# A change to a kernel

A Trainium2 kernel in Tile for eight cores. Each change is traced through the code before it is run; then its result is given, and at the end why.

## The inputs

From the reference program:

~~~python
D_MODEL = 2048
BATCH = 1
SEQ = 256
DEPTH = 1
MEM_LEN = 256
RWKV_HEADS = 16
RWKV_HEAD_DIM = 64
RWKV_WIDTH = RWKV_HEADS * RWKV_HEAD_DIM
ATT_Q_HEADS = 16
ATT_KV_HEADS = 4
ATT_HEAD_DIM = 64
ATT_WIDTH = ATT_Q_HEADS * ATT_HEAD_DIM
ATT_KV_WIDTH = ATT_KV_HEADS * ATT_HEAD_DIM
MIX_WIDTH = RWKV_WIDTH + ATT_WIDTH
WINDOW = 128
BLOCK = 128
DECAY_RANK = 96
ICLR_RANK = 96
VRES_RANK = 64
GATE_RANK = 256
GN_EPS = 64e-5
RWKV_COLS = 3 * RWKV_WIDTH + 2 * DECAY_RANK + 2 * ICLR_RANK + GATE_RANK
IN_COLS = RWKV_COLS + ATT_WIDTH + 2 * ATT_KV_WIDTH
N_BUCKETS = 32
MAX_DISTANCE = 128
XATT_HEADS = 4
XATT_HEAD_DIM = 128
XATT_WIDTH = XATT_HEADS * XATT_HEAD_DIM
N_GROUPS = 4
EXPERTS_PER_GROUP = 8
TOP_K = 2
D_EXPERT = 512
EPS = 1e-6
NEG_INF = -1e30
kernel_name = "hymba_rwkv7_swa_hmoe_encoder"
~~~

## The kernel

This version passes the check below. Parts that the changes do not touch are left out, as marked.

~~~python
import math
import ml_dtypes
import numpy as np
import concourse.bass as bass
from concourse import mybir
F = mybir.dt.float32
B = mybir.dt.bfloat16
A = mybir.ActivationFunctionType
ALU = mybir.AluOpType
AX = mybir.AxisListType.X
G8 = [list(range(8))]
LAM = math.exp(-0.5)
EPS = 1e-6
GN_EPS = 64e-5
T = 256
CAP = 64
ALL8 = ("core_a", "core_b", "hbm")
def input_shard_spec():
    last = {2: (None, ALL8), 3: (None, None, ALL8), 4: (None, None, None, ALL8)}
    return {
        "decay_w0": last[3], "decay_w2": last[4], "iclr_a0": last[3], "iclr_a2": last[4],
        "gate_w2": last[3], "k_k": last[2], "k_a": last[2], "r_k": last[2],
# ... lines 23 to 30 left out
def _t5_bucket(rel):
    nb, max_exact = 16, 8
    n = np.abs(rel)
    large = max_exact + (np.log(np.maximum(n, max_exact).astype(np.float32) / max_exact)
                         / math.log(128 / max_exact) * (nb - max_exact)).astype(np.int32)
    large = np.minimum(large, nb - 1)
    return np.where(rel > 0, nb, 0) + np.where(n < max_exact, n, large)
CONST_COLS = ["s0", "i0", "s1", "i1", "m2", "a2", "a4", "a8", "a16", "a32", "a64", "b2", "b4", "b8", "b16", "b32", "b64", "blk"]
def _constants():
    p, q = np.arange(128)[:, None], np.arange(128)[None, :]
    same = lambda m: (p // m) == (q // m)
    c = dict(s0=p < q, i0=p <= q, s1=p > q, i1=p >= q, m2=same(2), blk=same(64))
    for n in (2, 4, 8, 16, 32, 64):
# ... lines 44 to 56 left out
DBG = None
def kernel(tc, ins, outs):
    nc = tc.nc
    from contextlib import ExitStack
    with ExitStack() as st:
        _body(tc, nc, ins, outs[0], st)
def _body(tc, nc, ins, out, st):
    from contextlib import ExitStack
    V, S, P, PE, SY = nc.vector, nc.scalar, nc.gpsimd, nc.tensor, nc.sync
    def dbg(name, ap):
        if DBG is not None:
            d = nc.dram_tensor("dbg_" + name, list(ap.shape), ap.dtype)
            DBG[name] = "dbg_" + name
            SY.dma_start(out=d[tuple(slice(None) for _ in ap.shape)], in_=ap)
    pp = st.enter_context(tc.sbuf_pool(name="persist", bufs=1))
    m = st.enter_context(tc.sbuf_pool(name="mid", bufs=1))
    dram = st.enter_context(tc.tile_pool(name="dram", bufs=1, space=bass.MemoryType.DRAM))
    psp = st.enter_context(tc.psum_pool(name="psum", bufs=5))
    psb = st.enter_context(tc.psum_pool(name="psumb", bufs=3))
    def ps(shape=(128, 512), dt=F):
        return psp.tile(list(shape), dt, name="ps", tag="ps")
    def pb(shape=(128, 512), dt=F):
        return psb.tile(list(shape), dt, name="pb", tag="pb")
    def pt(shape, dt, name, pool=None, tag=None):
        return (pool or pp).tile(list(shape), dt, name=name, tag=tag or name)
    def mtile(shape, dt, name, tag=None):
        return m.tile(list(shape), dt, name=name, tag=tag or name)
# ... lines 84 to 89 left out
    S.add_instruction(mybir.InstLoadActFuncSet(name=nc.get_next_instruction_name(), act_func_set_id=6, ins=[], outs=[]))
    wg, wu, wd = ins["expert_w_gate"], ins["expert_w_up"], ins["expert_w_down"]
    W = {}
    W1N = 6
    SLOT = {}
    def load_w(pool, tag, kind, e, half, dma=True):
        t = pool.tile([128, 4096], B, name="w", tag=tag)
        src = {"g": wg, "u": wu, "d": wd}[kind][0, e, 0].rearrange("(p k) c -> p (k c)", p=128)
        def piece(i):
            return SY.dma_start(out=t[:, 512 * i:512 * i + 512], in_=src[:, half * 4096 + 512 * i:half * 4096 + 512 * i + 512])
        def gate(eng, ap, n0, n1):
            eng.tensor_copy(t[0:1, :].rearrange("p (n c) -> p n c", c=512)[:, n0:n1, 0], ap.broadcast_to((1, n1 - n0)))
        SLOT[kind, e, half] = (pool, tag)
        W[kind, e, half] = t[:].rearrange("p (k c) -> p k c", k=2 if kind == "d" else 8)
        if dma:
            for i in range(8):
                piece(i)
        return gate, piece
    def warm(n, lhsT, rhs):
        p_ = pb((lhsT.shape[-1], rhs.shape[-1]))
        for _ in range(n):
            PE.matmul(p_[:], lhsT, rhs, start=True, stop=True)
    chain = lambda: tc.high_priority(offset=100000)
    ep = tc.sbuf_pool(name="early", bufs=1)
    e = ep.__enter__()
    pid = SY.partition_id()
    LR = 3072
# ... lines 117 to 122 left out
    for t in range(2):
        SY.dma_start(out=xt[:, t, :], in_=ins["x"][0, t * 128:(t + 1) * 128, :])
    rows = lambda ap: ap.rearrange("o (n p) -> (o n) p", p=128)
    pid_a = S.partition_id()
    S.dma_start(out=rowA[0:16, :], in_=rows(ins["norm_mix"][:, :]))
    S.dma_start(out=rowA[16:17, 0:80], in_=ins["shift_prev"][0:1, bass.ds(pid_a * 80 + LR, 80)])
    S.dma_start(out=rowA[17:18, 0:80], in_=ins["shift_next"][0:1, bass.ds(pid_a * 80 + LR, 80)])
    cf = pt([80, 4], F, "cf", e)
    pid_p = P.partition_id()
    P.dma_start(out=cf[:], in_=d_coef[bass.ds(pid_p * 80, 80), :])
    rcol = {}
    nrow = [0]
    def loadrow(q, name, src, n=1):
        i = nrow[0]
        rcol[name] = i
        nrow[0] += n
        q.dma_start(out=rowB[i:i + n, :], in_=src)
# ... lines 140 to 155 left out
    def load_win(n, gate=None):
        parts = dict(specs)[n]
        tot = sum(x[1] for x in parts)
        t = e.tile([128, 16, tot], B, name="win_" + n)
        if gate is not None:
            P.tensor_copy(t[0:1, 0, 0:1], gate)
        o = 0
        for off, w in parts:
            SY.dma_start(out=t[:, :, o:o + w], in_=win[:, :, bass.ds(off, w)])
            o += w
        wcols[n] = t
# ... lines 167 to 182 left out
    EPSB, ZB, GNB, L2B, ONEB = dv[:, 9:10], dv[:, 10:11], dv[:, 11:12], dv[:, 12:13], dv[:, 13:14]
    cst = mtile([128, 128 * len(CONST_COLS)], B, "cst")
    SY.dma_start(out=cst[:], in_=d_packed[:, :])
    C = {n: cst[:, 128 * i:128 * (i + 1)] for i, n in enumerate(CONST_COLS)}
    C["ident"] = identb[:]
# ... lines 188 to 190 left out
    p_ = ps((128, 18), B)
    PE.transpose(p_[:], rowA[:], identb[0:18, 0:18])
    V.tensor_copy(vecA[:], p_[:])
    def vc(name, j=0, parts=slice(0, 128)):
        i = rcol[name] + j
        return vec[parts, i:i + 1]
    def c0(dst, a, b):
        V.tensor_tensor(dst, a, b, ALU.add)
        V.tensor_scalar(dst, dst, -1.0, 1.0, ALU.mult, ALU.add)
    c0(dv[0:80, 3:4], vecA[0:80, 16:17], vecA[0:80, 17:18])
    def rsqrt(dst, src, scale, bias, tmp, parts=slice(0, 128)):
        S.activation(tmp, src, A.Ln, bias=bias[parts], scale=scale)
        return S.activation(dst, tmp, A.Exp, bias=ZB[parts], scale=-0.5)
    def sigmoid_of_negexp(ap, parts=slice(0, 128)):
        S.activation(ap, ap, A.Ln, bias=ONEB[parts], scale=1.0)
        return S.activation(ap, ap, A.Exp, bias=ZB[parts], scale=-1.0)
# ... lines 207 to 219 left out
    P.dma_start(out=oh[:], in_=d_onehot[:, :])
    bmv = mtile([128, 3, 512], F, "bmv", "H7")
    P.dma_start(out=bmv[:, 2, :], in_=d_maskvec[:, :].broadcast_to((128, 512)))
    tb = mtile([32, 2], B, "tb")
    P.dma_start(out=tb[:], in_=ins["rel_bias_table"][:, :])
    sk_b = mtile([128, 2], B, "sk_b")
    P.dma_start(out=sk_b[:], in_=ins["att_sink"][:, :].broadcast_to((128, 2)))
# ... lines 227 to 230 left out
    P.dma_start(out=fnb_b[:], in_=ins["final_norm"][:].unsqueeze(0).broadcast_to((128, 256)))
    P.dma_start(out=rb_b[:, 0:4], in_=ins["router_coarse_b"][:, :].broadcast_to((128, 4)))
    P.dma_start(out=rb_b[:, 4:36], in_=ins["router_fine_b"][:, :, :].rearrange("o a b -> o (a b)").broadcast_to((128, 32)))
    P.dma_start(out=ohc[:], in_=d_eye8[bass.ds(pid_p, 1), :].broadcast_to((128, 8)))
# ... lines 235 to 237 left out
    class Hl(list):
        def at(self, k, a, t=slice(0, 256)):
            return self[k // 8][:, k % 8, a, t]
    def transposed_hilo(src, ncol, name, pt_, ngrp, alloc, sq):
# ... lines 242 to 248 left out
        for k4 in range(4):
# ... lines 250 to 255 left out
            if k4 % ngrp == ngrp - 1:
                for k in range(4):
                    for j in range(k4 - ngrp + 1, k4 + 1):
                        kk = j * 4 + k
                        last = S.activation(hl.at(kk, 0), banks[j][:, k, :], A.Copy, scale=ncol(kk))
                        V.scalar_tensor_tensor(hl.at(kk, 1), banks[j][:, k, :], ncol(kk), hl.at(kk, 0), ALU.mult, ALU.subtract)
        rsqrt(rstd[:], ss[:], 1.0 / 2048, EPSB, tmp[:])
        return hl, rstd
    def bcast_tok(rstd, name, pt_, pool):
        dg = pt([128, 2, 128], F, name + "_dg", pool)
        for t in range(2):
            V.tensor_scalar(dg[:, t, :], identf[:], rstd[:, t:t + 1], None, ALU.mult)
        p_ = pt_((128, 256))
        PE.matmul(p_[:], onesf[:], dg[:].rearrange("p a b -> p (a b)"), start=True, stop=True)
        r = pt([128, 256], F, name, pool)
        V.tensor_copy(r[:], p_[:])
        return r
# ... lines 273 to 288 left out
    def proj(n, w, pt_):
        p_ = pt_((128, 256))
        t = wcols[n]
        for n_ in range(16):
            k = (n_ % 4) * 4 + n_ // 4
            PE.matmul(p_[0:w], t[:, k, :], hl.at(k, 0), start=(n_ == 0), stop=False)
            last_mm[0] = PE.matmul(p_[0:w], t[:, k, :], hl.at(k, 1), start=False, stop=(n_ == 15))
        return p_
    rbcs = {}
    def padded(n, w, pt_):
        p_ = proj(n, w, pt_)
        u = pt([w, 258], F, "up_" + n, e)
        P.memset(u[:, 0:1], 0.0)
        P.memset(u[:, 257:258], 0.0)
        if "x" not in rbcs:
            rbcs["x"] = bcast_tok(rstd, "rbc", ps, e)
        V.tensor_tensor(u[:, 1:257], p_[0:w], rbcs["x"][0:w], ALU.mult)
        return u
    def shift(u, w, cc, mp, mn, o):
        V.tensor_scalar(o, u[:, 1:257], cc, None, ALU.mult)
        V.scalar_tensor_tensor(o, u[:, 0:256], mp, o, ALU.mult, ALU.add)
        return V.scalar_tensor_tensor(o, u[:, 2:258], mn, o, ALU.mult, ALU.add)
    def bcast(pairs):
        with tc.collective(replica_groups=G8, shared_outs=[o for o, _, _, _ in pairs], sems=len(pairs)) as cc:
            incs = []
            for (o, i, mode, pat), sem in zip(pairs, cc.sems):
                incs.append(cc.remote_dma_broadcast_einops(o, i, remote_sem=sem, **{mode: pat}))
            for (o, i, mode, pat), sem, inc in zip(pairs, cc.sems, incs):
                cc.wait_inc(sem, inc, acquire=[o])
    with chain():
        hl, rstd = transposed_hilo(xt, lambda k: vecA[:, k:k + 1], "x", ps, 4, lambda i: mtile([128, 8, 2, 256], B, "x_hl", f"E{2 + i}"), sq)
        mt = mtile([128, 2, 2048], B, "mt", "E0")
        for t in range(2):
            SY.dma_start(out=mt[:, t, :], in_=ins["mem"][0, t * 128:(t + 1) * 128, :])
        u = padded("lr", 80, ps)
        lr_mm = last_mm[0]
        s80 = slice(0, 80)
        sl = pt([80, 256], F, "s_lr", e)
        lr_shift = shift(u, 80, dv[0:80, 3:4], vecA[0:80, 16:17], vecA[0:80, 17:18], sl[:])
# ... lines 328 to 336 left out
        bcast([(lrg[:].rearrange("p r a b -> p r (a b)"), lrs[:].rearrange("p a b -> p (a b)"), "repeat", "R p f -> S p R f")])
    with tc.issue_after(lr_act.ins):
        sqm_ = mtile([128, 512], B, "sqm_")
        mss = mtile([128, 8], F, "mss")
# ... lines 341 to 348 left out
    load_win("kv", lrs[0:1, 1, 0:1])
    with chain(), tc.issue_after(lr_mm.ins), tc.issue_after(lrs_done.ins):
        uk = padded("k", 128, ps)
        with tc.issue_after(last_mm[0].ins):
            p_ = ps((128, 36), B)
            PE.transpose(p_[:], rowB[:], identb[0:36, 0:36])
# ... lines 355 to 364 left out
    with tc.issue_after(lrs_done.ins):
# ... lines 366 to 369 left out
        for h in range(2):
            p_ = pb()
            PE.matmul(p_[:], tb[:, h:h + 1].broadcast_to((32, 128)), oh[:], start=True, stop=True)
            bv = bmv[:, h, :]
            V.tensor_tensor(bv, p_[:], bmv[:, 2, :], ALU.add)
            dsc = dscs[h] = dram.tile([128, 512], F, name=f"dsc{h}")
            P.dma_start(out=dsc[:], in_=bv)
    wkv = mtile([128, 2, 16, 128], B, "wkv", "E1")
    wk, wv = wkv[:, 0], wkv[:, 1]
    for t in (wk, wv):
        P.tensor_copy(t[0:1, 0, 0:1], lrg[0:1, 0, 0, 0:1])
    SY.dma_start(out=wk, in_=ins["xatt_wk"][0].rearrange("(k p) c -> p k c", p=128))
    SY.dma_start(out=wv, in_=ins["xatt_wv"][0].rearrange("(k p) c -> p k c", p=128))
    wout = mtile([128, 16, 256], B, "wout", "H3")
    P.tensor_copy(wout[0:1, 0, 0:1], lrg[0:1, 0, 0, 0:1])
    SY.dma_start(out=wout[:], in_=ins["w_out"][0].rearrange("(k p) c -> p k c", p=128))
    SY.dma_start(out=xme[:], in_=ins["x"][0].rearrange("(t p) c -> p t c", p=128)[:, :, bass.ds(pid * 256, 256)])
    SY.dma_start(out=wq[:], in_=ins["xatt_wq"][0].rearrange("(k p) c -> p k c", p=128))
    SY.dma_start(out=wo[:], in_=ins["xatt_wo"][0].rearrange("(k p) c -> p k c", p=128))
    SY.dma_start(out=wr[:, :, 0:4], in_=ins["router_coarse_w"][0].rearrange("(k p) c -> p k c", p=128))
    SY.dma_start(out=wr[:, :, 4:36], in_=ins["router_fine_w"][0].rearrange("(k p) c -> p k c", p=128))
    fl = lambda t: t[:].rearrange("p a b -> p (a b)")
    with chain():
        def lowrank(name):
            p_ = ps((128, 256))
            seg = lmap[name]
            for j, (i, R) in enumerate(seg):
                for a in range(2):
                    last_mm[0] = PE.matmul(p_[:], lw[:, i, :], lrg[:, R, a, :], start=(j == 0 and a == 0), stop=(j == len(seg) - 1 and a == 1))
            return p_
        P0 = mtile([128, 3, 2, 256], F, "P0", "H0")
        P1 = mtile([128, 3, 2, 256], F, "P1", "H1")
        sig = P0[:, 0]
        X4 = P0[:, 1:3].rearrange("p z o t -> p (z o) t")
        aa, kd, bz = P1[:, 0], P1[:, 1], P1[:, 2]
        OA = mtile([128, 2, 256], F, "OA")
        OB = mtile([128, 2, 256], F, "OB")
        GB = mtile([128, 2, 256], F, "GB")
        kkr, kk2, kkn, kb = OA[:, 0], OA[:, 1], OB[:, 0], OB[:, 1]
        V.tensor_scalar(kkr, kc, vc("k_k"), None, ALU.mult)
        S.activation(kk2, kkr, A.Square, bias=ZB)
        p_kk = ps((128, 256))
        PE.matmul(p_kk[:], blkf[:], kk2, start=True, stop=True)
        V.tensor_scalar(kk2, p_kk[:], 1e-24, None, ALU.max)
        S.activation(kk2, kk2, A.Ln, bias=ZB, scale=float(2.0 ** 40))
        S.activation(kk2, kk2, A.Exp, bias=L2B, scale=-0.5)
        V.tensor_tensor(kkn, kkr, kk2, ALU.mult)
        kka = mtile([128, 2, 256], F, "kka")
        V.tensor_scalar(kka[:, 0, :], kc, vc("k_a"), None, ALU.mult)
        V.tensor_scalar(kka[:, 1, :], kc, dv[:, 8:9], None, ALU.mult)
        for z in range(2):
            S.activation(sig[:, z, :], lowrank(f"w{z}")[:], A.Exp, bias=dv[:, 4 + z:5 + z], scale=-1.0)
        sigmoid_of_negexp(sig)
        for z in range(2):
            S.activation(aa[:, z, :], lowrank(f"a{z}")[:], A.Exp, bias=dv[:, 6 + z:7 + z], scale=-1.0)
        with tc.issue_after(last_mm[0].ins):
            p_v = proj("v", 128, pb)
            p_q = proj("q", 128, pb)
            p_kv = proj("kv", 128, pb)
        sigmoid_of_negexp(aa)
        gg, bon = GB[:, 0], GB[:, 1]
        sig4 = sig.rearrange("p z (j t) -> p (z j) t", j=2)
        csv = P0[:, 1:3].rearrange("p z o (j t) -> p z o j t", j=2)
        cs4, csx4 = csv[:, :, 1], csv[:, :, 0]
        sigz = sig.rearrange("p z (j t) -> p z j t", j=2)
        for i in range(4):
            V.tensor_tensor_scan(cs4[:, i // 2, i % 2, :], onesf[:], sig4[:, i, :], 0.0, ALU.mult, ALU.add)
        cm = mtile([128, 4], F, "cm")
        tot = mtile([128, 4], F, "tot")
        z4 = lambda t_: t_.rearrange("p (z j) -> p z j", z=2)
        V.tensor_copy(z4(cm[:]), cs4[:, :, :, 63])
        V.tensor_copy(z4(tot[:]), cs4[:, :, :, 127])
        V.tensor_tensor(cs4, cs4, z4(cm[:]).unsqueeze(3).broadcast_to((128, 2, 2, 128)), ALU.subtract)
        V.tensor_tensor(csx4, cs4, sigz, ALU.subtract)
        ex = mtile([128, 6, 256], F, "ex", "H4")
        fx = lambda t_: t_.rearrange("p a b -> p (a b)")
        S.activation(fx(ex[:, 0:3, :]), fx(X4[:, 0:3, :]), A.Exp, bias=ZB, scale=-LAM)
        S.activation(fx(ex[:, 3:6, :]), fx(X4[:, 1:4, :]), A.Exp, bias=ZB, scale=LAM)
        EX = [(ex[:, 0, :], ex[:, 1, :], ex[:, 3, :]), (ex[:, 5, :], ex[:, 4, :], ex[:, 2, :])]
        ssc = mtile([128, 2], F, "ssc")
        t4 = mtile([128, 2], F, "t4")
        V.tensor_tensor(t4[:, 0:1], tot[:, 0:1], cm[:, 0:1], ALU.subtract)
        V.tensor_tensor(t4[:, 0:1], t4[:, 0:1], cm[:, 1:2], ALU.add)
        V.tensor_tensor(t4[:, 1:2], tot[:, 2:3], cm[:, 2:3], ALU.subtract)
        V.tensor_tensor(t4[:, 1:2], t4[:, 1:2], cm[:, 3:4], ALU.add)
        S.activation(ssc[:], t4[:], A.Exp, bias=ZB, scale=-LAM)
        ARBK = mtile([128, 2, 2, 2, 2, 128], F, "ARBK", "H2")
        AR, BK = ARBK[:, 0], ARBK[:, 1]
        j2 = lambda ap: ap.rearrange("p (j t) -> p j t", j=2)
        for z in range(2):
            P.tensor_tensor(kd[:, z, :], aa[:, z, :], kka[:, 0, :], ALU.mult)
            P.tensor_tensor(kd[:, z, :], kd[:, z, :], kka[:, 1, :], ALU.add)
            V.tensor_tensor(bz[:, z, :], aa[:, z, :], kkn, ALU.mult)
            V.scalar_tensor_tensor(AR[:, z, :, 0, :], j2(kkn), -1.0, j2(EX[z][0]), ALU.mult, ALU.mult)
            V.tensor_tensor(AR[:, z, :, 1, :], j2(rc), j2(EX[z][1]), ALU.mult)
            V.tensor_tensor(BK[:, z, :, 0, :], j2(bz[:, z, :]), j2(EX[z][2]), ALU.mult)
            bk_op = V.tensor_tensor(BK[:, z, :, 1, :], j2(kd[:, z, :]), j2(EX[z][2]), ALU.mult)
        kb_op = P.tensor_tensor(kb, kd[:, 0, :], kd[:, 1, :], ALU.add)
        V.scalar_tensor_tensor(kb, kb, vc("r_k"), rc, ALU.mult, ALU.mult)
        with tc.issue_after(kb_op.ins):
            for h in range(2):
                for qb in range(2):
                    P.dma_start(out=bias[:, h, qb, :], in_=bass.AP(tensor=dscs[h][:].tensor, offset=255 - 128 * qb, ap=[[511, 128], [1, 256]]))
        M3 = [mtile([128, 4, 3, 128], F, f"M3_{z}", f"H{z}") for z in range(2)]
        HL = mtile([128, 2, 8, 128], B, "HL")
        hi, lo = HL[:, 0], HL[:, 1]
        T3 = mtile([128, 3, 8, 128], B, "T3", "H4")
        TT, TM, Wt = T3[:, 0], T3[:, 1], T3[:, 2]
        def bmask(n, k=4):
            return C[n].unsqueeze(1).broadcast_to((128, k, 128))
        for z in range(2):
            s_, i_ = C[f"s{z}"], C[f"i{z}"]
            si = cst[:, 256 * z:256 * z + 256]
            for j in range(2):
                for h in range(2):
                    u_ = z * 4 + j * 2 + h
                    p_ = ps()
                    hs = slice(64 * h, 64 * h + 64)
                    rhs = AR[hs, z, j].rearrange("p a t -> p (a t)")
                    PE.matmul(p_[:, 0:256], BK[hs, z, j, 0, :], rhs, start=True, stop=True)
                    m3_mm = PE.matmul(p_[:, 256:512], BK[hs, z, j, 1, :], rhs, start=True, stop=True)
                    V.tensor_tensor(hi[:, u_, :], p_[:, 0:128], s_, ALU.mult)
                    V.tensor_tensor(M3[z][:, u_ % 4, 0, :], p_[:, 128:256], i_, ALU.mult)
                    m12 = M3[z][:, u_ % 4, 1:3, :].rearrange("p a t -> p (a t)")
                    m3_act = S.copy(m12, p_[:, 256:512])
                    P.tensor_tensor(m12, m12, si, ALU.mult)
                    V.tensor_tensor(lo[:, u_, :], p_[:, 0:128], hi[:, u_, :], ALU.subtract)
            us = slice(4 * z, 4 * z + 4)
            P.tensor_tensor(lo[:, us, :], lo[:, us, :], bmask(f"s{z}"), ALU.mult)
    uv = pt([128, 258], F, "up_v", e)
    P.memset(uv[:, 0:1], 0.0)
    P.memset(uv[:, 257:258], 0.0)
    V.tensor_tensor(uv[:, 1:257], p_v[:], rbcs["x"][:], ALU.mult)
    shift(uv, 128, dv[:, 2:3], vc("mup2"), vc("mun2"), vcn)
    V.tensor_tensor(qa, p_q[:], rbcs["x"][:], ALU.mult)
    V.tensor_tensor(kva, p_kv[:], rbcs["x"][:], ALU.mult)
    SY.dma_start(out=kdup[64:128, :], in_=kva[0:64, :])
    ep.__exit__(None, None, None)
    w1 = st.enter_context(tc.sbuf_pool(name="w1", bufs=W1N, reuse_waits="tile"))
    mT = w1.tile([128, 4096], B, name="mT", tag="w")[:].rearrange("p (k t) -> p k t", k=16)
    ORDER = [(kd_, ee, half) for half in range(2) for kd_, ee in (("g", 0), ("g", 1), ("u", 0), ("u", 1))]
    ORDER += [("d", 0, 0), ("d", 1, 0), ("d", 0, 1), ("d", 1, 1)]
    ORDER += [(kd_, ee, half) for kd_ in "gu" for half in range(2) for ee in (2, 3)] + [("d", ee, half) for half in range(2) for ee in (2, 3)]
    NRES = W1N + 11
    for x_ in ORDER[:W1N - 2]:
        load_w(w1, "w", *x_)
    with chain():
        def batch4(g, fn, n=128, dt=F):
            p_ = ps((128, 4, n), dt)
            for i in range(4):
                fn(p_[:, i, :], 4 * g + i)
            return p_
        for g in range(2):
            us = slice(4 * g, 4 * g + 4)
            V.tensor_tensor(TT[:, us, :], hi[:, us, :], bmask("m2"), ALU.mult)
            V.tensor_tensor(TT[:, us, :], TT[:, us, :], bmask("ident"), ALU.add)
            p_ = batch4(g, lambda o, u_: PE.transpose(o, TT[:, u_, :], C["ident"]), dt=B)
            S.copy(TM[:, us, :], p_[:])
        for s_ in (2, 4, 8, 16, 32, 64):
            nb = 64 // s_
            half = lambda ap, b: ap.rearrange("p (n two s) -> p n two s", two=2, s=s_)[:, :, b, :]
            for g in range(2):
                us = slice(4 * g, 4 * g + 4)
                mcol, tcol = (0, 1) if g == 0 else (1, 0)
                last = s_ == 64
                pa = batch4(g, lambda o, u_: PE.matmul(o, hi[:, u_, :], TM[:, u_, :], start=True, stop=True))
                V.tensor_tensor(Wt[:, us, :], pa[:], bmask(("a" if g == 0 else "b") + str(s_)), ALU.mult)
                def upT(o, u_):
                    PE.matmul(o, C["ident"], half(TT[:, u_, :], tcol), start=True, stop=False)
                    PE.matmul(o, Wt[:, u_, :], half(TT[:, u_, :], tcol), start=False, stop=True)
                def upM(o, u_):
                    PE.matmul(o, C["ident"], half(TM[:, u_, :], mcol), start=True, stop=False)
                    PE.matmul(o, TT[:, u_, :], half(Wt[:, u_, :], mcol), start=False, stop=True)
                ev = lambda t_, col: t_[:, us, :].rearrange("p u (n two s) -> p u n two s", two=2, s=s_)[:, :, :, col, :]
                pq = ps((128, 2, 4, 64))
                if not last:
                    for i in range(4):
                        upM(pq[:, 1, i, :], 4 * g + i)
                for i in range(4):
                    upT(pq[:, 0, i, :], 4 * g + i)
                if not last:
                    S.copy(ev(TM, mcol), pq[:, 1].rearrange("p u (n s) -> p u n s", s=s_))
                (V.tensor_copy if last and g else S.copy)(ev(TT, tcol), pq[:, 0].rearrange("p u (n s) -> p u n s", s=s_))
    whl = []
    mf = w1.tile([128, 4096], B, name="mf", tag="w")[:].bitcast(F).rearrange("p (k c) -> p k c", k=16)
    i0 = rcol["nmem"]
    for n_, w_ in enumerate((wk, wv)):
        hl_ = mtile([128, 2, 16, 128], B, f"whl{n_}", f"E{2 + n_}")
        whl.append(hl_)
        for q_ in range(8):
            ks = slice(2 * q_, 2 * q_ + 2)
            P.tensor_tensor(mf[:, ks, :], w_[:, ks, :], vec[:, i0 + 2 * q_:i0 + 2 * q_ + 2].unsqueeze(2).broadcast_to((128, 2, 128)), ALU.mult)
            P.tensor_copy(hl_[:, 0, ks, :], mf[:, ks, :])
            P.tensor_tensor(hl_[:, 1, ks, :], mf[:, ks, :], hl_[:, 0, ks, :], ALU.subtract)
    cen = mtile([128, 128], F, "cen", "sqm_")
    V.scalar_tensor_tensor(cen[:], blkf[:], -1.0 / 64, identf[:], ALU.mult, ALU.add)
    F5 = mtile([128, 2048], F, "F5", "H5")
    BKt = F5[:, 0:512].rearrange("p (a b c) -> p a b c", a=2, b=2)
    Vt = F5[:, 512:768].rearrange("p (j c) -> p j c", j=2)
    SA = F5[:, 768:1280].rearrange("p (u c) -> p u c", u=8)
    st1 = F5[:, 1280:1536].rearrange("p (z h c) -> p z h c", z=2, h=2)
    rf = [F5[:, 1536 + 256 * i:1792 + 256 * i].rearrange("p (u c) -> p u c", u=4) for i in range(2)]
    P.memset(st1, 0.0)
    with chain():
        p_ = ps((128, 2, 128))
        for j in range(2):
            PE.transpose(p_[:, j, :], vcn[:, j * 128:(j + 1) * 128], identf[:])
        S.copy(Vt, p_[:])
        p_ = ps((128, 4, 128))
        for z in range(2):
            for i in range(2):
                PE.transpose(p_[:, 2 * z + i, :], BK[:, z, z, i, :], identf[:])
        S.copy(BKt.rearrange("p a b c -> p (a b) c"), p_[:])
    p_ = pb((128, 256))
    PE.matmul(p_[:], blkf[:], kb, start=True, stop=True)
    V.tensor_tensor(bon, p_[:], vcn, ALU.mult)
    p_ = pb((128, 256))
    for j, (i, R) in enumerate(lmap["g"]):
        for a in range(2):
            PE.matmul(p_[:], lw[:, i, :], lrg[:, R, a, :], start=(j == 0 and a == 0), stop=(j == len(lmap["g"]) - 1 and a == 1))
    V.scalar_tensor_tensor(bon, bon, vc("ln_x_bias"), p_[:], ALU.add, ALU.mult)
    S.activation(gg, p_[:], A.Copy, scale=vc("ln_x_gain"))
    P.tensor_copy(kdup[0:64, :], kva[0:64, :])
    vA = mtile([128, 2, 64], F, "vA")
    p_ = pb((128, 2, 64))
    for t in range(2):
        PE.transpose(p_[:, t, :], kva[64:128, t * 128:(t + 1) * 128], identf[64:128, 64:128])
    S.copy(vA[:], p_[:])
    mx = mtile([128, 16], F, "mx")
    for h in range(2):
        p_ = pb()
        for qb in range(2):
            PE.matmul(p_[:, qb * 256:(qb + 1) * 256], qa[64 * h:64 * h + 64, qb * 128:(qb + 1) * 128], kdup[64 * h:64 * h + 64, :], start=True, stop=True)
        V.scalar_tensor_tensor(sc[:, 2 * h:2 * h + 2, :].rearrange("p a b -> p (a b)"), p_[:], 0.125, bias[:, h].rearrange("p a b -> p (a b)"), ALU.mult, ALU.add)
    V.tensor_reduce(mx[:, 0:4], sc, AX, ALU.max)
    for h in range(2):
        V.tensor_scalar(mx[:, 4 + 2 * h:6 + 2 * h], mx[:, 2 * h:2 * h + 2], sk[:, h:h + 1], -1.0, ALU.max, ALU.mult)
    for i in range(4):
        S.activation(sc[:, i, :], sc[:, i, :], A.Exp, bias=mx[:, 4 + i:5 + i], scale=1.0, accum_out=mx[:, 8 + i:9 + i])
# ... lines 609 to 615 left out
    for i2 in range(2):
        p_ = pb((128, 4, 128))
        for i in range(2):
            for kb_ in range(2):
                PE.transpose(p_[:, 2 * i + kb_, :], sc[:, 2 * i2 + i, kb_ * 128:(kb_ + 1) * 128], identf[:])
        S.copy(pT[:, 2 * i2:2 * i2 + 2].rearrange("p a b c -> p (a b) c"), p_[:])
    p_ya = pb((128, 256))
    for h in range(2):
        for qb in range(2):
# ... lines 625 to 627 left out
    S.activation(yg[:], p_ya[:], A.Square, bias=ZB)
    p_ = pb((128, 256))
    PE.matmul(p_[0:1], onesf[:, 0:1], yg[:], start=True, stop=True)
    ssa = mtile([1, 256], F, "ssa")
    S.copy(ssa[:], p_[0:1])
    V.tensor_scalar(yg[:], p_ya[:], vc("att_out_gain"), None, ALU.mult)
    yas = mtile([128, 2, 256], B, "yas")
# ... lines 635 to 640 left out
    dbg("ya", yg[:])
    with tc.issue_after(m3_act.ins):
        for k4 in range(4):
            p_ = pb((128, 4, 256), B)
            for k in range(4):
                for t in range(2):
                    kk = k4 * 4 + k
                    PE.transpose(p_[:, k, t * 128:(t + 1) * 128], mt[:, t, kk * 128:(kk + 1) * 128], C["ident"])
            for i in range(2):
                S.copy(mT[:, 4 * k4 + 2 * i:4 * k4 + 2 * i + 2, :], p_[:, 2 * i:2 * i + 2, :])
    load_w(m, "E1", *ORDER[W1N - 2])
    LATE = list(zip(ORDER[W1N - 1:NRES], [(m, t_) for t_ in ("H4", "H0", "H1", "H2", "H5")] + [(m, t_) for t_ in ("E2", "H3", "E0", "E3", "H7")] + [(w1, "w"), (w1, "w")]))
    late_state = dict(n=0, cur=None, last=None)
    def late_loads(n1, eng, ap):
# ... lines 655 to 665 left out
        for piece, i in todo:
            with ExitStack() as es_:
                if ls["last"] is not None:
                    es_.enter_context(tc.issue_after(ls["last"].ins))
                ls["last"] = piece(i)
    first = [0, 1, 6, 7]
    second = [2, 3, 4, 5]
    def unit(u_):
        return u_ // 4, (u_ // 2) % 2, u_ % 2
    with chain():
        for ph, units in enumerate((first, second)):
            p_r = ps((128, 4, 64))
            for i, u_ in enumerate(units):
                z, j, h = unit(u_)
                PE.matmul(p_r[:, i, :], M3[z][:, u_ % 4, 1, :], Vt[:, j, 64 * h:64 * h + 64], start=(i == 0), stop=(ph == 0 and i == 3), skip_group_check=True)
            if ph == 1:
                for i, u_ in enumerate(units):
                    z, j, h = unit(u_)
                    PE.matmul(p_r[:, i, :], AR[:, z, j, 0, :], st1[:, z, h, :], start=False, stop=(i == 3), skip_group_check=True)
            rbf = mtile([128, 4, 64], B, f"rbf{ph}")
            S.copy(rbf[:], p_r[:])
            V.tensor_copy(rf[ph], p_r[:])
            p_x = ps((128, 4, 64))
            for i, u_ in enumerate(units):
                PE.matmul(p_x[:, i, :], TT[:, u_, :], rbf[:, i, :], start=True, stop=True)
            xb = mtile([128, 4, 64], B, f"xb{ph}")
            S.copy(xb[:], p_x[:])
            V.tensor_tensor(rf[ph], rf[ph], xb[:], ALU.subtract)
            p_a = ps((128, 4, 64))
            for i, u_ in enumerate(units):
                PE.matmul(p_a[:, i, :], hi[:, u_, :], xb[:, i, :], start=True, stop=False)
                PE.matmul(p_a[:, i, :], lo[:, u_, :], xb[:, i, :], start=False, stop=True)
            rr = mtile([128, 4, 64], B, f"rr{ph}")
            V.tensor_tensor(rr[:], p_a[:], rf[ph], ALU.add)
            p_c = ps((128, 4, 64))
            for i, u_ in enumerate(units):
                PE.matmul(p_c[:, i, :], TT[:, u_, :], rr[:, i, :], start=True, stop=True)
            for k2 in range(2):
                uu = units[2 * k2]
                V.tensor_tensor(SA[:, uu:uu + 2, :], p_c[:, 2 * k2:2 * k2 + 2, :], xb[:, 2 * k2:2 * k2 + 2, :], ALU.add)
            if ph == 0:
                p_s = ps((128, 2, 128))
                for z in range(2):
                    uu = 0 if z == 0 else 6
                    PE.matmul(p_s[:, z, :], BKt[:, z, 1, :], Vt[:, z, :], start=True, stop=False)
                    PE.matmul(p_s[:, z, :], BKt[:, z, 0, :], SA[:, uu:uu + 2, :].rearrange("p a b -> p (a b)"), start=False, stop=True)
                for z in range(2):
                    for h in range(2):
                        hs = slice(64 * h, 64 * h + 64)
                        (V.tensor_scalar if h else (lambda o_, i_, s_, *_: S.activation(o_, i_, A.Copy, scale=s_)))(
                            st1[hs, z, h, :], p_s[hs, z, 64 * h:64 * h + 64], ssc[hs, z:z + 1], None, ALU.mult)
        p_y = [ps((128, 128)) for _ in range(2)]
        ops = []
        for j in range(2):
            for h in range(2):
                o_ = p_y[j][64 * h:64 * h + 64, :]
                hv = slice(64 * h, 64 * h + 64)
                zf, zs = (0, 1) if j == 0 else (1, 0)
                uf, us_ = zf * 4 + j * 2 + h, zs * 4 + j * 2 + h
                ops.append((0, o_, Vt[:, j, hv], M3[zf][:, uf % 4, 2, :]))
                ops.append((1, o_, Vt[:, j, hv], M3[zs][:, us_ % 4, 2, :]))
                ops.append((2, o_, SA[:, uf, :], M3[zf][:, uf % 4, 0, :]))
                ops.append((3, o_, st1[:, zs, h, :], AR[:, zs, j, 1, :]))
                ops.append((4, o_, SA[:, us_, :], M3[zs][:, us_ % 4, 0, :]))
        for n_, o_, l_, r_ in sorted(ops, key=lambda x: x[0]):
            y_mm = PE.matmul(o_, l_, r_, start=(n_ == 0), stop=(n_ == 4), skip_group_check=True)
        OA2 = mtile([128, 2, 256], F, "OA2", "OA")
        OB2 = mtile([128, 2, 256], F, "OB2", "OB")
        y, y2, var = OA2[:, 0], OA2[:, 1], OB2[:, 1]
        for j in range(2):
            (S.copy if j else V.tensor_copy)(y[:, j * 128:(j + 1) * 128], p_y[j][:])
        p_m = ps((128, 256))
        PE.matmul(p_m[:], cen[:], y, start=True, stop=True)
# ... lines 739 to 750 left out
    late_loads(17, P, rr[0:1, 0, 0:1])
    with tc.issue_after(y_mm.ins):
        p_ab = pb((128, 256))
        PE.matmul(p_ab[:], onesf[0:8, :], ssag[:], start=True, stop=True)
        p_at = [pb((128, 256)) for _ in range(2)]
        for mi in range(2):
            for k in range(8):
                for a in range(2):
                    at_mm = PE.matmul(p_at[mi][:], wout[:, 8 + k, mi * 128:(mi + 1) * 128], yag[:, k, a * 256:(a + 1) * 256], start=(k == 0 and a == 0), stop=(k == 7 and a == 1))
    with tc.issue_after(at_mm.ins):
        mbc = bcast_tok(mrstd, "mbc", pb, m)
        p_ = ps((128, 256))
        for k in range(16):
# ... lines 764 to 766 left out
    abc = mtile([128, 256], F, "abc")
    with tc.issue_after(gn_op.ins), tc.issue_after(yrs_op.ins):
        rsqrt(abc[:], p_ab[:], 1.0 / 1024, EPSB, abc[:])
        for mi in range(2):
# ... lines 771 to 773 left out
    with chain():
# ... lines 775 to 782 left out
        dbg("h1", h1[:])
    with chain(), tc.issue_after(yrs_op.ins):
        late_loads(37, V, yrs[0:1, 1, 0:1])
    late_prio = chain()
    late_prio.__enter__()
    lp = st.enter_context(tc.sbuf_pool(name="late", bufs=1, reuse_waits="tile"))
    def lt(shape, dt, name, tag=None):
        return lp.tile(list(shape), dt, name=name, tag=tag or name)
    LOC = dict(tmpx=(m, "OA"), sqm=(m, "OA"), sqh=(m, "OB"), hq=(m, "GB"), hm=(m, "GB"), lgg=(m, "lw"),
               eg=(m, "cst"), qp=(m, "H7"), qg=(m, "H6"), Yg1=(m, "HL"), og=(pp, "xc"), Yg0=(pp, "xc"),
               Xs=(m, "H6"), og_=(m, "H6"), H=(pp, "g8"), SelT=(pp, "g8"), o=(pp, "wq"), hh=(pp, "wo"),
               ssh=(m, "oh"), ssg=(m, "sqm_"), pr=(m, "yg"), prT=(m, "ssa"), hts=(m, "yas"), ios=(m, "ssag"), SelB=(m, "mbc_dg"),
               hT0=(m, "mbc"), hT1=(m, "kka"), ob=(m, "yrs"), sqo=(m, "abc"), qx=(m, "rbf0"), os=(m, "xb0"), lgs=(m, "rr0"), lg=(m, "rbf1"),
               fm=(m, "xb1"), ind=(m, "rr1"), oneb=(m, "vA"))
    def lt(shape, dt, name):
        pool, tag = LOC.get(name, (lp, name))
        return pool.tile(list(shape), dt, name=name, tag=tag)
# ... lines 800 to 809 left out
    for mi in range(2):
        P.tensor_tensor(sqh[:, mi, :], h1[:, mi, :], h1[:, mi, :], ALU.mult)
    with tc.issue_after(wr_mm.ins):
        p_q = [ps((128, 256)) for _ in range(4)]
        for mi in range(2):
            for a in range(2):
                for h in range(4):
                    q_mm = PE.matmul(p_q[h][:], wq[:, mi, h * 128:(h + 1) * 128], hq[:, mi, a, :], start=(mi == 0 and a == 0), stop=(mi == 1 and a == 1))
    with tc.issue_after(q_mm.ins):
        p_ss = ps((128, 2))
        for b in range(2):
# ... lines 821 to 823 left out
    for h in range(4):
        (S.copy if h % 2 else V.tensor_copy)(qp[:, h, :, 0:128], p_q[h][:].rearrange("p (b t) -> p b t", b=2))
    late_loads(55, V, qp[0:1, 3, 0, 0:1])
    qg = lt([128, 8, 129], F, "qg")
    bcast([(qg[:], qp[:].rearrange("p h b t -> p (h b) t"), "rearrange", "R p S f -> S p R f")])
    with tc.issue_after(q_mm.ins):
        for t in range(2):
            p_ = pb((128, 128))
            for k in range(16):
                for i in range(2):
# ... lines 834 to 841 left out
    s_mm = PE.matmul(p_s[:], qx[:, 0:128], kT[:], start=True, stop=True)
    with tc.issue_after(s_mm.ins):
        warm(4, hq[:, 0, 0, 0:128], wq[:, 0, :])
    V.tensor_reduce(rx[:, 6:7], p_s[:], AX, ALU.max)
# ... lines 846 to 850 left out
    p_ = ps((128, 2, 128))
    for t in range(2):
        PE.transpose(p_[:, t, :], pr[:, t * 128:(t + 1) * 128], identf[:])
    prT = lt([128, 2, 128], F, "prT")
    S.copy(prT[:], p_[:])
    p_o = ps((128, 128))
    for t in range(2):
        o_mm = PE.matmul(p_o[:], vX[:, t, :], prT[:, t, :], start=(t == 0), stop=(t == 1))
    with tc.issue_after(o_mm.ins):
        warm(8, hq[:, 0, 0, 0:128], wq[:, 0, :])
    os_ = lt([128, 2, 128], B, "os")
    S.copy(os_[:, 0, :], p_o[:])
    V.tensor_tensor(os_[:, 1, :], p_o[:], os_[:, 0, :], ALU.subtract)
    late_loads(68, V, os_[0:1, 1, 0:1])
    og = lt([128, 8, 2, 128], B, "og")
# ... lines 866 to 868 left out
        p_ = ps((128, 256))
# ... lines 870 to 876 left out
    for mi in range(2):
        if mi == 0:
            S.activation(hm[:, mi, 0, :], h2[:, mi, :], A.Copy, scale=vc("nmoe", mi))
        else:
            V.tensor_scalar(hm[:, mi, 0, :], h2[:, mi, :], vc("nmoe", mi), None, ALU.mult)
        with tc.issue_after(h2_op.ins):
            V.scalar_tensor_tensor(hm[:, mi, 1, :], h2[:, mi, :], vc("nmoe", mi), hm[:, mi, 0, :], ALU.mult, ALU.subtract)
        sq_op = P.tensor_tensor(sqm[:, mi, :], h2[:, mi, :], h2[:, mi, :], ALU.mult)
    with tc.issue_after(sq_op.ins):
        ios = lt([128, 256], F, "ios")
        P.iota(ios[:], [[1, 256]], base=-512, channel_multiplier=0, allow_small_or_imprecise_dtypes=True)
# ... lines 888 to 895 left out
    hts = lt([128, 2, 256], B, "hts")
    S.copy(hts[:], p_t[:])
    lgs = lt([128, 2, 38], F, "lgs")
    p_l = ps((128, 2, 38))
    for t in range(2):
# ... lines 901 to 903 left out
        for mi in range(2):
            l_mm = PE.matmul(p_l[:, t, 36:37], sqm[:, mi, t * 128:(t + 1) * 128], oneb[:, 0:1], start=(mi == 0), stop=(mi == 1))
    with tc.issue_after(l_mm.ins):
        warm(8, hm[:, 0, 0, 0:128], wq[:, 0, :])
    V.memset(lgs[:], 0.0)
    V.tensor_copy(lgs[:, :, 0:37], p_l[:, :, 0:37])
    H = lt([128, 2, 8, 256], B, "H")
# ... lines 911 to 919 left out
    rtb = lt([128, 2], B, "rtb")
    S.copy(rtb[:], rt[:])
    warm(6, rtb[:], hts[:].rearrange("p a b -> p (a b)"))
    b3 = lambda ap, n: ap.unsqueeze(2).broadcast_to((128, 2, n))
    V.tensor_tensor(lg[:, :, 0:36], lg[:, :, 0:36], b3(rt[:], 36), ALU.mult)
    V.tensor_tensor(lg[:, :, 0:36], lg[:, :, 0:36], rbias[:].unsqueeze(1).broadcast_to((128, 2, 36)), ALU.add)
# ... lines 926 to 930 left out
    V.tensor_tensor(cg[:], lg[:, :, 0:4], b3(sm[:, :, 0], 4), ALU.is_ge)
    V.tensor_tensor(ce[:], lg[:, :, 0:4], b3(sm[:, :, 0], 4), ALU.subtract)
    S.activation(ce[:], ce[:], A.Exp, bias=ZB)
    V.tensor_reduce(sm[:, :, 1], ce[:], AX, ALU.add)
# ... lines 935 to 944 left out
    ind = lt([128, 2, 32], B, "ind")
    i4 = lambda ap: ap.rearrange("p t (g e) -> p t g e", g=4)
    ohb = ohc[:].unsqueeze(1).broadcast_to((128, 2, 8))
    V.tensor_tensor(o1[:], fs[:], b3(sm[:, :, 2], 8), ALU.is_ge)
# ... lines 949 to 952 left out
    p_ = p_sl = ps((128, 2, 32))
# ... lines 954 to 965 left out
    slb = lt([128, 2, 8], B, "slb")
    with tc.issue_after(r_mm.ins):
        p_c = pb((128, 32))
        for t in range(2):
            c_mm = PE.matmul(p_c[:], oneb[:], ind[:, t, :], start=(t == 0), stop=(t == 1))
        with tc.issue_after(c_mm.ins):
            warm(3, ind[:, 0, :], hts[:].rearrange("p a b -> p (a b)"))
    iop = lt([128, 2], F, "iop")
    P.iota(iop[:], [[128, 2]], base=0, channel_multiplier=1, allow_small_or_imprecise_dtypes=True)
    Xs = lt([128, 2, 16, 128], B, "Xs")
    Y = Xs[:].rearrange("p a k s -> p a (k s)")
    Hk = H[:].rearrange("p t r c -> p t (r c)").rearrange("p t (q k) -> p t q k", k=16)
    def gather(a):
        for k4 in range(0, 16, 4):
            p_ = ps((128, 4, 128))
            for kk in range(4):
                for t in range(2):
                    g_mm = PE.matmul(p_[:, kk, :], Hk[:, t, :, k4 + kk], SelB[:, t, a * 128:(a + 1) * 128], start=(t == 0), stop=(t == 1))
            ev_op = (S.copy if (k4 // 4) % 2 == 0 else V.tensor_copy)(Xs[:, a, k4:k4 + 4, :], p_[:])
        return g_mm, ev_op
    _, ev_op = gather(0)
    with tc.issue_after(ev_op.ins):
        V.tensor_tensor(o2[:], sel[:], o1[:], ALU.subtract)
        V.tensor_tensor(sm[:, :, 4], sm[:, :, 3], sm[:, :, 2], ALU.subtract)
        S.activation(sm[:, :, 4], sm[:, :, 4], A.Exp, bias=ZB)
        V.tensor_scalar(sm[:, :, 5], sm[:, :, 4], 1.0, None, ALU.add)
# ... lines 992 to 1003 left out
        V.tensor_copy(rgb[:, :, 0:2], rg[:])
        V.tensor_tensor(rgb[:, :, 2:4], rg[:], rgb[:, :, 0:2], ALU.subtract)
        V.tensor_tensor(fm[:].rearrange("p t g e -> p t (g e)"), p_sl[:], ind[:], ALU.mult)
        slot = lt([128, 2, 8], F, "slot")
# ... lines 1008 to 1016 left out
    def token_scalars():
        p_ = ps((128, 2, 4))
        for a in range(2):
            for t in range(2):
                PE.matmul(p_[:, a, :], SelB[:, t, a * 128:(a + 1) * 128], rgb[:, t, :], start=(t == 0), stop=(t == 1))
        V.tensor_reduce(rgs[:], p_[:].rearrange("p a (c v) -> p a v c", c=2), AX, ALU.add)
        V.tensor_scalar(nrg[:], rgs[:, :, 0], -1.0, None, ALU.mult)
        V.tensor_tensor(rgg[:], rgs[:, :, 0], rgs[:, :, 0], ALU.mult)
        V.tensor_tensor(rgg[:], rgg[:], rgs[:, :, 1], ALU.mult)
    SelT = lt([128, 2, 8, 256], B, "SelT")
    def scatter_mats(e4):
        if True:
            p4 = [pb((128, 2, 256)) for _ in range(2)]
            for ei in range(4):
                ee = e4 * 4 + ei
                for t in range(2):
                    PE.matmul(p4[ei // 2][:, ei % 2, t * 128:(t + 1) * 128], slb[:, t, ee:ee + 1].broadcast_to((128, 128)), C["ident"], start=True, stop=True)
            for hf in range(2):
                ee = e4 * 4 + hf * 2
                for a in range(2):
                    V.tensor_scalar(SelT[:, a, ee:ee + 2, :], p4[hf][:], iop[:, a:a + 1], None, ALU.is_equal)
    eg_ = lt([128, 2, 512], F, "eg")
    hh_ = lt([128, 2, 512], B, "hh")
    def gate_up(a, between=None):
        p_g, p_u = ps(), ps()
        for hf in range(2):
            if hf and between:
                between()
            for nm, p_ in (("g", p_g), ("u", p_u)):
                for k in range(8 * hf, 8 * hf + 8):
                    for b in range(2):
                        PE.matmul(p_[64 * b:64 * b + 64, :], Xs[:, a, k, 64 * b:64 * b + 64], W[nm, 2 * a + b, hf][:, k % 8, :], start=(k == 0), stop=(k == 15), skip_group_check=True)
        return p_g, p_u
    def act(a, p_g, p_u):
        hh = hh_[:, a, :]
        for q_ in range(2):
            cs = slice(256 * q_, 256 * q_ + 256)
            eg = eg_[:, a, cs]
            S.activation(eg, p_g[:, cs], A.Exp, bias=ZB, scale=nrg[:, a:a + 1])
            sigmoid_of_negexp(eg)
            V.tensor_tensor(eg, eg, p_g[:, cs], ALU.mult)
            V.scalar_tensor_tensor(hh[:, cs], p_u[:, cs], rgg[:, a:a + 1], eg, ALU.mult, ALU.mult)
    def hid_t(a):
        hT = lt([128, 4, 128], B, f"hT{a}")
        p_t = pb((128, 4, 128), B)
        for f in range(4):
            PE.transpose(p_t[:, f, :], hh_[:, a, :].rearrange("p (q k) -> p k q", k=4)[:, f, :], C["ident"])
        S.copy(hT[:], p_t[:])
        return hT
    def down(a, hT, c, p_, f):
        for b in range(2):
            mm = PE.matmul(p_[64 * b:64 * b + 64, :], hT[:, f, 64 * b:64 * b + 64], W["d", 2 * a + b, f // 2][:, f % 2, c * 512:(c + 1) * 512], start=(f == 0), stop=(f == 3), skip_group_check=True)
        return mm
    def evac(a, c, p_):
        (S.copy if c % 2 else V.tensor_copy)(Y[:, a, c * 512:(c + 1) * 512], p_[:])
    gu0 = gate_up(0, token_scalars)
    for i_ in range(24 - NRES):
        load_w(*SLOT[ORDER[i_]], *ORDER[NRES + i_])
    g_mm, _ = gather(1)
    act(0, *gu0)
    with tc.issue_after(g_mm.ins):
        scatter_mats(0)
    gu1 = gate_up(1, lambda: scatter_mats(1))
    hT = hid_t(0)
    act(1, *gu1)
    for c in range(4):
        p_ = ps()
# ... lines 1084 to 1100 left out
    sqo = lt([128, 256], F, "sqo")
    p_t = [pb((128, 256)) for _ in range(2)]
    with tc.issue_after(d_mm.ins):
      for t in range(2):
        for mi in range(2):
# ... lines 1106 to 1117 left out
    def finish(fsg, og_):
        for t in range(2):
            V.tensor_reduce(fr[:, t, 0:1], fsg[:, t].rearrange("p r f -> p f r"), AX, ALU.add)
            rsqrt(fr[:, t, 0:1], fr[:, t, 0:1], 1.0 / 2048, EPSB, fr[:, t, 1:2])
            for q_ in range(2):
                v_ = og_[:, t, 4 * q_:4 * q_ + 4].rearrange("p r f -> p (r f)")
                if q_:
                    S.activation(v_, v_, A.Copy, scale=fr[:, t, 0:1])
                else:
                    V.tensor_scalar(v_, v_, fr[:, t, 0:1], None, ALU.mult)
                SY.dma_start(out=out[0, t * 128:(t + 1) * 128, 1024 * q_:1024 * q_ + 1024], in_=v_)
# ... lines 1129 to 1131 left out
    with tc.If(flag > 0):
# ... lines 1133 to 1136 left out
        for k4 in range(0, 16, 4):
            p_ = ps((128, 4, 256), B)
            for kk in range(4):
                for t in range(2):
                    PE.transpose(p_[:, kk, t * 128:(t + 1) * 128], H2k[:, t, :, k4 + kk], C["ident"])
            S.copy(X2[:, k4:k4 + 4, :], p_[:])
        gm = lt([128, 2, 4], F, "gm")
        rr2 = lt([128, 2], F, "rr2")
# ... lines 1145 to 1152 left out
        for ee in range(4):
            for i_, (kd_, half) in enumerate([(kd_, half) for kd_ in "gud" for half in range(2)]):
                load_w(*ring[(6 * ee + i_) % 12], kd_, ee, half)
            for t in range(2):
                p_g, p_u = ps(), ps()
                for nm, p_ in (("g", p_g), ("u", p_u)):
                    for k in range(16):
                        PE.matmul(p_[:], X2[:, k, t * 128:(t + 1) * 128], W[nm, ee, k // 8][:, k % 8, :], start=(k == 0), stop=(k == 15))
                e2 = mtile([128, 512], F, "e2", "cst")
                S.activation(e2[:], p_g[:], A.Exp, bias=ZB, scale=nr2[:, t:t + 1])
                sigmoid_of_negexp(e2[:])
                V.tensor_tensor(e2[:], e2[:], p_g[:], ALU.mult)
                hh2 = pt([128, 512], B, "hh2", tag="wo")
                V.scalar_tensor_tensor(hh2[:], p_u[:], gm[:, t, ee:ee + 1], e2[:], ALU.mult, ALU.mult)
                p_t = pb((128, 4, 128), B)
                for f in range(4):
                    PE.transpose(p_t[:, f, :], hh2[:].rearrange("p (q k) -> p k q", k=4)[:, f, :], C["ident"])
                hT2 = mtile([128, 4, 128], B, "hT2", "mbc")
                S.copy(hT2[:], p_t[:])
                for c in range(4):
                    p_ = ps()
# ... lines 1174 to 1183 left out
        for t in range(2):
            p_ = pb((128, 256))
            for mi in range(2):
                PE.matmul(p_[:, mi * 128:(mi + 1) * 128], h2[:, mi, t * 128:(t + 1) * 128], identf[:], start=True, stop=True)
# ... lines 1188 to 1196 left out
~~~

## The check

Each version is built for the chip and then run in the instruction-level simulator with its race detector on. The run must end, and the outputs must be finite and agree with the reference within bounds. A version can fail by a data race, a semaphore race, a deadlock, NaN or inf, wrong values, a read of memory that it has not written, or a refusal by the build. The simulator fills memory that was never written with NaN and refuses most reads of bytes that still belong to an earlier tile. Tile gives a tile its slot at its first write; tiles of one tag take their slots in the order in which the code first writes them, while other ready work may be reordered; a deadlock over slots is found when the kernel is built.

## Change 1, to the kernel above

~~~diff
--- before.py
+++ after.py
@@ -477,25 +477,31 @@
         TT, TM, Wt = T3[:, 0], T3[:, 1], T3[:, 2]
         def bmask(n, k=4):
             return C[n].unsqueeze(1).broadcast_to((128, k, 128))
+        units8 = [(z, j, h) for z in range(2) for j in range(2) for h in range(2)]
+        arz = lambda z, j, h: AR[64 * h:64 * h + 64, z, j].rearrange("p a t -> p (a t)")
         for z in range(2):
-            s_, i_ = C[f"s{z}"], C[f"i{z}"]
-            si = cst[:, 256 * z:256 * z + 256]
+            us = slice(4 * z, 4 * z + 4)
+            p_ = ps((128, 4, 128))
             for j in range(2):
                 for h in range(2):
-                    u_ = z * 4 + j * 2 + h
-                    p_ = ps()
                     hs = slice(64 * h, 64 * h + 64)
-                    rhs = AR[hs, z, j].rearrange("p a t -> p (a t)")
-                    PE.matmul(p_[:, 0:256], BK[hs, z, j, 0, :], rhs, start=True, stop=True)
-                    m3_mm = PE.matmul(p_[:, 256:512], BK[hs, z, j, 1, :], rhs, start=True, stop=True)
-                    V.tensor_tensor(hi[:, u_, :], p_[:, 0:128], s_, ALU.mult)
-                    V.tensor_tensor(M3[z][:, u_ % 4, 0, :], p_[:, 128:256], i_, ALU.mult)
-                    m12 = M3[z][:, u_ % 4, 1:3, :].rearrange("p a t -> p (a t)")
-                    m3_act = S.copy(m12, p_[:, 256:512])
-                    P.tensor_tensor(m12, m12, si, ALU.mult)
-                    V.tensor_tensor(lo[:, u_, :], p_[:, 0:128], hi[:, u_, :], ALU.subtract)
-            us = slice(4 * z, 4 * z + 4)
-            P.tensor_tensor(lo[:, us, :], lo[:, us, :], bmask(f"s{z}"), ALU.mult)
+                    m3_mm = PE.matmul(p_[:, 2 * j + h, :], BK[hs, z, j, 0, :], AR[hs, z, j, 0, :], start=True, stop=True)
+            V.tensor_tensor(hi[:, us, :], p_[:], bmask(f"s{z}"), ALU.mult)
+            V.tensor_tensor(lo[:, us, :], p_[:], hi[:, us, :], ALU.subtract)
+    with tc.issue_after(m3_mm.ins):
+        for z, j, h in units8:
+            u_ = z * 4 + j * 2 + h
+            hs = slice(64 * h, 64 * h + 64)
+            p_ = pb((128, 384))
+            PE.matmul(p_[:, 0:128], BK[hs, z, j, 0, :], AR[hs, z, j, 1, :], start=True, stop=True)
+            PE.matmul(p_[:, 128:384], BK[hs, z, j, 1, :], arz(z, j, h), start=True, stop=True)
+            V.tensor_tensor(M3[z][:, u_ % 4, 0, :], p_[:, 0:128], C[f"i{z}"], ALU.mult)
+            m12 = M3[z][:, u_ % 4, 1:3, :].rearrange("p a t -> p (a t)")
+            m3_act = S.copy(m12, p_[:, 128:384])
+            P.tensor_tensor(m12, m12, cst[:, 256 * z:256 * z + 256], ALU.mult)
+    for z in range(2):
+        us = slice(4 * z, 4 * z + 4)
+        P.tensor_tensor(lo[:, us, :], lo[:, us, :], bmask(f"s{z}"), ALU.mult)
     uv = pt([128, 258], F, "up_v", e)
     P.memset(uv[:, 0:1], 0.0)
     P.memset(uv[:, 257:258], 0.0)
~~~

### Trace

1. The diff, hunk by hunk.
 - `units8` and `arz` are Python helpers. `arz` views `AR[64h:64h+64, z, j]` as 64 x 256.
 - The per-unit `p_ = ps()` (one bank per z, j, h) is replaced by `p_ = ps((128, 4, 128))`, one per z. It is tag `ps`, 4*128*4 = 2048 bytes, exactly one bank. Four matmuls write columns `2*j + h`.
 - `hi` and `lo` are now written by one VectorE instruction each per z, 128 x 4 x 128.
 - The M3 matmuls move out of `chain()` into `issue_after(m3_mm.ins)`, with `pb((128, 384))` per unit: 1536 bytes, tag `pb`, 3 slots.
 - The mask multiply of `lo` on GpSimd moves behind the M3 loop.

2. Names and shapes. `m3_mm` now names the last `hi` matmul (z=1, j=1, h=1), and `m3_act` the last `S.copy` of the M3 loop. The printed reader `with tc.issue_after(m3_act.ins)` still finds a ScalarE instruction.
 - `s_`, `i_`, `si` and `rhs` are gone. In the printed lines the next `s_` is a fresh loop variable, and `us` is reassigned where used.
 - `cst[:, 256 * z:256 * z + 256]` is columns s0,i0 for z=0 and s1,i1 for z=1, as `CONST_COLS` orders them. No fault here.

3. Values of `hi` and `lo`. For z=0, column i=2j+h holds BK_hs^T AR_hs for unit i. `hi[:, 0:4]` takes it times s0, and `lo[:, 0:4]` takes `p_` minus `hi`, then the mask s0. For z=1 the units are 4..7. That is the same arithmetic as the removed lines, batched. Each VectorE instruction has one PSUM input and SBUF inputs beside it, which the Trainium skill's PSUM page allows (at most one tensor input from PSUM). `lo` is masked before its reader, `PE.matmul(p_a[:, i, :], lo[:, u_, :], ...)`, which stands far below; the access history orders that. The numbers agree.

4. Values of M3. Unit (0,0,0): `p_[:, 0:128]` is BK0^T AR1, masked with i0 into M3 column 0. `p_[:, 128:384]` is BK1^T [AR0|AR1], copied into columns 1 and 2 and masked with [s0|i0]. Middle unit (1,0,0), u_=4: M3_1 column group 0, masks i1 and [s1|i1]. Last (1,1,1), u_=7: group 3. All 8 units are covered, and the readers `M3[z][:, u_ % 4, ...]` find the same contents as before.

5. Question: can the eight new `pb` tiles deadlock against `p_v`, `p_q`, `p_kv`? Those three hold all 3 slots when M3 unit 0 asks for one. They are released by `V.tensor_tensor(uv[:, 1:257], p_v[:], ...)` and the `qa` and `kva` multiplies, which are now traced after the M3 loop.
 - Those reads need only the projections, `rbcs["x"]`, `uv` and the destinations. None depends on M3. The `uv` memsets on GpSimd depend on nothing in the M3 loop either.
 - `issue_after(m3_mm.ins)` adds edges only on TensorE, and those three reads run on VectorE.
 - Ready work may be taken ahead of a matmul waiting for a slot, so `uv` can run and free the first slot. After that units 0, 1, 2 take slots, and each slot is freed by its VectorE and ScalarE reads. No cycle appears in the printed lines.

6. Slots of the SBUF tags. `M3_0` takes H0 from `P0`, whose readers are the scan and `ex` instructions. `M3_1` takes H1 from `P1`, whose readers are the BK and kb instructions. All are traced earlier and none waits on M3. `T3` still takes H4 from `ex` at the first `TT` write, after the AR and BK writes have read `ex`. Moving M3 later does not alter the write order within any tag.

7. Question: do the four matmuls into one `ps` bank collide? Their operands are `BK[hs, z, j, 0, :]` and `AR[hs, z, j, 0, :]` with `hs = slice(64 * h, 64 * h + 64)`. The contraction covers 64 rows, starting at partition 0 for h=0 and 64 for h=1.
 - The TensorE page takes the row position of a matmul from where its operands start in SBUF. So h=0 is row tile 0 and h=1 is row tile 64, in one tiling mode.
 - Sequence for z=0: (0,0) at row 0 to columns 0:128; (0,1) at row 64 to 128:256; (1,0) at row 0 to 256:384; (1,1) at row 64 to 384:512. All go to partitions 0-127 of one bank.
 - Matmuls in different row groups run concurrently. The page gives start offsets of about 4 ns, while a 128-column stream lasts tens of ns. So the second matmul writes the bank while the first still does.

8. Is anything ordering the pairs? The Trainium skill on PSUM says different row tiles cannot access one PSUM bank at the same time and that software must synchronise them; two such writes into one bank and quadrant raise PSUM_COLLISION, measured at 4 or more fp32 columns. Here there are 128 columns. Disjoint columns do not help, since the rule goes by bank and quadrant. Between two TensorE instructions Tile supplies only queue order, and the four matmuls are written back to back in `for j ... for h` with no wait between. Their in-order completion does not stop the overlap.

9. Comparison with the removed lines: `p_ = ps()` stood inside the h loop, so h=0 and h=1 wrote different live tiles, and hence different banks; both matmuls of one tile had the same `hs`. The attention scores likewise take a fresh `pb()` per h. The new shared tile removes that separation.

10. The new `pb((128, 384))` tiles. Both matmuls of a tile use the same `hs`, so one row tile per PSUM tile. Consecutive units alternate h but are in different tiles, and each slot is freed by its VectorE and ScalarE reads before another tile takes it. This part is sound.

11. Accumulation bits in the shared bank. Each of the four matmuls has start=True and stop=True. A start clears bits over the bank, not data, and nothing accumulates there, so the finished columns keep their values as far as the flags go.

12. Weighing. Values, masks, slots and tags hold. The fault found is in step 7: alternating row tiles 0 and 64 write one bank back to back, for both z, on every schedule that issues them adjacently. It is met at the first `hi` block, before anything downstream could show wrong values. The forecast is a PSUM bank conflict, reported as a data race; the remaining doubt is whether the detector models overlap of row tiles.

Verdict before the run: it fails with a data race (chance of passing: 17 in 100).

### Result

The version failed with a data race.

~~~text
concourse.bass_interp.WorkerRaceCondition: Worker process crashed during simulation: 1 (exit code 1), 2 (exit code 1), 3 (exit code 1), 4 (exit code 1), 5 (exit code 1), 6 (exit code 1), 7 (exit code 1), 8 (exit code 1)
Worker 1 raised bass_rust.PsumBankConflict: PSUM bank conflict (core 0): PE WRITE(ps_694) and the earlier PE WRITE(ps_694) both use PSUM bank 4, partitions 0-31, and nothing orders them: the earlier instruction is PE instruction #491 and engine PE is only synchronized with PE instructions through #298. PSUM collision: two Tensor Engine matmuls from different row tiles (stationary operands at SBUF partitions 0 and 64, tiling mode 64x128) write the same PSUM bank quadrant (partitions 0-127 and 0-127) without ordering. The PE array runs different row tiles of one tiling mode concurrently; on trn2 [cut]
Prior Instruction I-695 :  PE Matmult wait:S[DVE_88]>=89 out=[dt.float32@ps_694_set:[[512, 128], [1, 128]]] in=[dt.float32@ARBK_669_set:[[2048, 64], [1, 128]], dt.float32@ARBK_669_set+1024:[[2048, 64], [1, 128]]] start_tensor_calc=True stop_tensor_calc=True tile_size=(64, 128) tile_position=(0, 0)  layer=timed_kernel
Current Instruction I-696 :  PE Matmult out=[dt.float32@ps_694_set+128:[[512, 128], [1, 128]]] in=[dt.float32@ARBK_669_set+131072:[[2048, 64], [1, 128]], dt.float32@ARBK_669_set+132096:[[2048, 64], [1, 128]]] start_tensor_calc=True stop_tensor_calc=True tile_size=(64, 128) tile_position=(64, 0)  layer=timed_kernel
Prior Instruction Traceback:
File "kernel.py", line 62, in kernel
_body(tc, nc, ins, outs[0], st)
File "kernel.py", line 488, in _body
m3_mm = PE.matmul(p_[:, 2 * j + h, :], BK[hs, z, j, 0, :], AR[hs, z, j, 0, :], start=True, stop=True)
~~~

## Trying a fix

Steps 7 and 8 found this fault: I-695 (h=0, stationary operand at partition 0) and I-696 (h=1, partition 64) write columns 0:128 and 128:256 of ps_694 in bank 4 unordered. The repair needs one PSUM tile per h, with only j batched in it.

~~~diff
--- before.py
+++ after.py
@@ -481,12 +481,12 @@
         arz = lambda z, j, h: AR[64 * h:64 * h + 64, z, j].rearrange("p a t -> p (a t)")
         for z in range(2):
-            us = slice(4 * z, 4 * z + 4)
-            p_ = ps((128, 4, 128))
-            for j in range(2):
-                for h in range(2):
-                    hs = slice(64 * h, 64 * h + 64)
-                    m3_mm = PE.matmul(p_[:, 2 * j + h, :], BK[hs, z, j, 0, :], AR[hs, z, j, 0, :], start=True, stop=True)
-            V.tensor_tensor(hi[:, us, :], p_[:], bmask(f"s{z}"), ALU.mult)
-            V.tensor_tensor(lo[:, us, :], p_[:], hi[:, us, :], ALU.subtract)
+            for h in range(2):
+                hs = slice(64 * h, 64 * h + 64)
+                uh = lambda ap: ap[:, 4 * z:4 * z + 4, :].rearrange("p (j h) t -> p j h t", h=2)[:, :, h, :]
+                p_ = ps((128, 2, 128))
+                for j in range(2):
+                    m3_mm = PE.matmul(p_[:, j, :], BK[hs, z, j, 0, :], AR[hs, z, j, 0, :], start=True, stop=True)
+                V.tensor_tensor(uh(hi), p_[:], bmask(f"s{z}", 2), ALU.mult)
+                V.tensor_tensor(uh(lo), p_[:], uh(hi), ALU.subtract)
     with tc.issue_after(m3_mm.ins):
         for z, j, h in units8:
~~~

Each bank now takes writes of one row tile only; reuse of a slot waits for the VectorE reads. Four tiles are made against five ps slots. The view picks units 4z+h and 4z+2+h, matching j=0 and j=1. The M3 tiles already keep one hs each. The failing version was built, so its pb order did not deadlock. A later fault that the stop hid is the remaining doubt, and it weighs little. Chance of passing: 88 in 100.

The patched version passed the check.

The run confirms that one PSUM tile per h closes the conflict and that no second fault stops the check; the patched version was not run on a chip. It cures the fault. Eight VectorE instructions build `hi` and `lo` where change 1 had four. "Each bank now takes writes of one row tile only" is false over time: a slot can later serve the other h, after the reads of its earlier tile.

## Why change 1 failed

Different row tiles may not access one PSUM bank at the same time, and software must order them: the rule stands in the Trainium skill's PSUM page. Before the change, `p_ = ps()` inside the h loop kept h=0 and h=1 in different live tiles, and hence different banks. The fault is not only the detector's: for such writes the page measured error 1004 at four or more fp32 columns per matmul. This kernel on a chip: not run.

The trace in hindsight. Steps 7 and 8 decided it. The message confirms them and settles step 12's doubt whether the detector models row tiles.

Step 6 is false in "`M3_0` takes H0 from `P0`, whose readers are the scan and `ex` instructions": the subtractions that write `cs4` and `csx4`, the `cm` and `tot` copies and both activations of `sigmoid_of_negexp(sig)` read `P0` too. Its list for `P1`, "the BK and kb instructions", is short in the same way: `sigmoid_of_negexp(aa)`, the `kd` instructions and the `bz` multiply read `P1` as well. All of these are traced before the M3 writes and none waits on M3, so the conclusion is unaffected.

Step 5's freedom from a slot deadlock over `pb` is borne out: the failing version's build reached simulation, and the patched version passed. The pass also bears out the values of steps 3 and 4, within the bounds of the check. Steps 2, 5 and 6 speak for printed lines only.

To carry over. When a change merges matmul outputs into one PSUM tile, list the start partition of each matmul's SBUF operands; if they differ in row tile, in one tiling mode, and write the same quadrant of one bank, each row tile needs its own bank, or a wait or an explicit drain between them, even where the columns are disjoint.
